# A change to a kernel

A Trainium2 kernel in raw Bass. Each change is traced through the code before it is run; then its result is given, and at the end why.

## The inputs

From the reference program:

~~~python
D_MODEL = 1024
BATCH = 1
SEQ = 256
DEPTH = 2
GRID_W = 64
CTX_LEN = 256
RMS_EPS = 1e-6
N_MOD = 9
D_FF = 2816
POOL_WINDOWS = (2, 4, 8, 16)
POOL_GROUPS = len(POOL_WINDOWS)
POOL_DIM = D_MODEL // 2
POOL_GROUP_DIM = POOL_DIM // POOL_GROUPS
MLA_HEADS = D_MODEL // 128
QK_NOPE_DIM = 64
QK_ROPE_DIM = 32
QK_HEAD_DIM = QK_NOPE_DIM + QK_ROPE_DIM
V_HEAD_DIM = 64
Q_LORA_RANK = 768
KV_LORA_RANK = 256
ROPE_AXIS_DIM = QK_ROPE_DIM // 2
ROPE_THETA = 10000.0
ATTN_SCALE = 1.0 / math.sqrt(QK_HEAD_DIM)
QBLOCK = 128
AB_IN_DIM = POOL_DIM + Q_LORA_RANK + KV_LORA_RANK + QK_ROPE_DIM
AB_OUT_DIM = POOL_DIM + MLA_HEADS * V_HEAD_DIM
CONV_DIM = D_MODEL
CONV_WIDTH = 3
N_EVEN = (DEPTH + 1) // 2
N_ODD = DEPTH // 2
kernel_name = 'hybrid_pool_mla_shortconv_dit_block'
_drawn_inputs = setup_inputs
def setup_inputs(seed: int = 0) -> dict:
    key = jax.random.key(seed)
    ks = jax.random.split(key, 24)
    def nrm(k, shape, scale):
        return jax.random.normal(k, shape, jnp.float32) * scale
    D, F = D_MODEL, D_FF
    return {
        'x': nrm(ks[0], (BATCH, SEQ, D), 1.0),
        'c': nrm(ks[1], (BATCH, D), 1.0),
        'ctx': nrm(ks[2], (BATCH, CTX_LEN, D), 1.0),
        'c_ctx': nrm(ks[3], (D,), 1.0),
        'norm_g': 1.0 + nrm(ks[4], (DEPTH, 3, D), 0.02),
        'w_mod': nrm(ks[5], (DEPTH, D, N_MOD * D), 0.5 * D ** -0.5),
        'b_mod': nrm(ks[6], (DEPTH, N_MOD * D), 0.02),
        'ffn_w_gate': nrm(ks[7], (DEPTH, 2, D, F), D ** -0.5),
        'ffn_w_up': nrm(ks[8], (DEPTH, 2, D, F), D ** -0.5),
        'ffn_w_down': nrm(ks[9], (DEPTH, 2, F, D), F ** -0.5),
        'ab_w_in': nrm(ks[10], (N_EVEN, D, AB_IN_DIM), D ** -0.5),
        'pool_w': nrm(ks[11], (N_EVEN, POOL_GROUPS, POOL_GROUP_DIM, POOL_GROUP_DIM), POOL_GROUP_DIM ** -0.5),
        'pool_scale': 1.0 + nrm(ks[12], (N_EVEN, POOL_DIM), 0.1),
        'q_norm_g': 1.0 + nrm(ks[13], (N_EVEN, Q_LORA_RANK), 0.02),
        'w_uq': nrm(ks[14], (N_EVEN, Q_LORA_RANK, MLA_HEADS * QK_HEAD_DIM), Q_LORA_RANK ** -0.5),
        'kv_norm_g': 1.0 + nrm(ks[15], (N_EVEN, KV_LORA_RANK), 0.02),
        'w_ukv': nrm(ks[16], (N_EVEN, KV_LORA_RANK, MLA_HEADS * (QK_NOPE_DIM + V_HEAD_DIM)), KV_LORA_RANK ** -0.5),
        'ab_w_out': nrm(ks[17], (N_EVEN, AB_OUT_DIM, D), AB_OUT_DIM ** -0.5),
        'conv_w_in': nrm(ks[18], (N_ODD, D, 3 * CONV_DIM), D ** -0.5),
        'conv_w': nrm(ks[19], (N_ODD, CONV_WIDTH, CONV_DIM), CONV_WIDTH ** -0.5),
        'conv_w_out': nrm(ks[20], (N_ODD, CONV_DIM, D), CONV_DIM ** -0.5),
        'final_norm_g': 1.0 + nrm(ks[21], (D,), 0.02),
    }
def setup_inputs(seed=0):
    import zlib
    import numpy as np
    out = dict(_drawn_inputs(seed))
    spreads = {}
    factors = {'ctx': 4.654,
     'norm_g': 3.898,
     'q_norm_g': 8.0,
     'w_uq': 2.669,
     'kv_norm_g': 8.0,
     'final_norm_g': 2.765}
    for name, (base, spread) in spreads.items():
        noise = np.random.default_rng([zlib.crc32(name.encode()), seed]).standard_normal(out[name].shape)
        drawn = base * np.exp(spread * noise) if base else spread * noise
        out[name] = __import__('jax').numpy.asarray(drawn.astype(out[name].dtype))
    for name, factor in factors.items():
        out[name] = (out[name] * factor).astype(out[name].dtype)
    return out
~~~

## The kernel

This version passes the check below. Parts that the changes do not touch are left out, as marked.

~~~python
import numpy as np
import concourse.bass as bass
from concourse import mybir
from contextlib import ExitStack
D, T, FF = 1024, 256, 2816
P = 128
KT = D // P
STEPS = FF // (2 * P)
BLOCK = 3
CH = 2048
RING = 3
MIX_CHUNKS, CONV_CHUNKS = 16, 16
HEADS, NOPE, ROPE, VD = 8, 64, 32, 64
QR, KVR = 768 // P, 256 // P
PAIRS = HEADS // 2
EPS = 1e-6
ATTN_SCALE = 1.0 / float(np.sqrt(NOPE + ROPE))
WINDOWS = (2, 4, 8, 16)
PAD = 8
PW = T + 2 * PAD
LAYERS, NMOD = 2, 9
HALVES = 2 * NMOD
HALF = 512
PARAM = {}
_at = 0
for _name, _n in (("norm_g", LAYERS * 3 * KT), ("b_mod", LAYERS * NMOD * KT), ("pool_scale", 4), ("q_norm_g", QR),
                  ("kv_norm_g", KVR), ("conv_w", 3 * KT), ("final_norm_g", KT), ("cond", 2 * KT)):
    PARAM[_name] = _at
    _at += _n
N_PARAM = _at
PASS = [0, 49, 82, 131]
MIX, CONV = 33, 115
N_CHUNKS = 164
START_HALVES = 4
MOD = {0: (4, 1, (0, 1, 2, 3, 4)), 1: (20, 2, (1, 4)), 2: (28, 2, (1, 4)), 3: (36, 0, ())}
BOTH = MOD[1][0]
TAKEN = {0: 1, "mix": 33, 1: 41, 2: 73, "conv": 105, 3: 113}
def mod_slot(p, position):
    first, ahead, positions = MOD[p]
    return first + ahead + positions.index(position), len(positions)
def ring(n, i=0):
    return n % RING, i + (n // RING + 1)
def conditions(half):
    return 2 if half < BOTH else 1
def mod_ops(half):
    return conditions(half) * KT
def mod_steps_before(half):
    return sum(mod_ops(h) for h in range(START_HALVES, half))
def build(nc, stream, w_mod, x_h, x_g, params, consts, inv_count, out):
    f32, f32r = mybir.dt.float32, mybir.dt.float32r
    ALU, ACT, AX = mybir.AluOpType, mybir.ActivationFunctionType, mybir.AxisListType
    ADD, SUB, MUL = ALU.add, ALU.subtract, ALU.mult
    place = [16512]
    def sb(name, shape, dt, at=None):
        size = 4 * int(np.prod(shape[1:]))
        if at is None:
            at = place[0]
            place[0] += (size + 31) // 32 * 32
        t = nc.alloc_sbuf_tensor_at(name, shape, dt, offset=at)
        where[name] = at
        return t
    where = {}
    raw = sb("raw", [P, RING, CH], f32)
    w_hi = sb("w_hi", [P, RING, CH], f32r)
    w_lo = sb("w_lo", [P, RING, CH], f32r)
    mod_raw = sb("mod_raw", [P, 2, 4, HALF], f32)
    resid = sb("resid", [P, 2, KT, T], f32)
    mod_acc = sb("mod_acc", [P, 2, HALF], f32)
    u_hi = sb("u_hi", [P, KT, 2 * T], f32r)
    u_lo = sb("u_lo", [P, KT, 2 * T], f32r)
    scratch = sb("scratch", [P, KT, T], f32)
    silu = sb("silu", [P, 4 * T], f32)
    prod = sb("prod", [P, 4 * T], f32)
    mix_hi = sb("mix_hi", [P, KT, T], f32r)
    mix_lo = sb("mix_lo", [P, KT, T], f32r)
    kvn_hi = sb("kvn_hi", [P, KVR, 2 * T], f32r)
    kvn_lo = sb("kvn_lo", [P, KVR, 2 * T], f32r)
    region_q = sb("cq", [P, 10 * T], f32)
    region_kv = sb("ckv_region", [P, 8 * T], f32)
    std = sb("std", [P, T], f32)
    rstd = sb("rstd", [P, T], f32)
    par = sb("par", [P, N_PARAM], f32)
    con = sb("con", [P, P + 2 * T], f32)
    ones = sb("ones", [P, P], f32)
    mod_out = sb("mod_out", [P, LAYERS * NMOD * KT, 2], f32)
    gain_scale = sb("gain_scale", [P, KT], f32)
    cond = sb("cond", [P, KT, 2], f32)
    eps = sb("eps", [P, 1], f32)
    table = sb("table", [P, 2], f32)
    stat = sb("stat", [P, 4, 16], f32)
    mod_sum = sb("mod_sum", [P, 4, 2], f32)
    assert place[0] <= nc.sbuf_usable_end, place[0]
    hid_hi = sb("hid_hi", [P, 2 * BLOCK, 2 * T], f32r, where["mix_hi"])
    hid_lo = sb("hid_lo", [P, 2 * BLOCK, 2 * T], f32r, where["mix_hi"] + 16 * BLOCK * T)
    start_mod = [sb(f"start_mod{n}", [P, 4, HALF], f32, at) for n, at in enumerate(
        [where["mod_raw"], where["mod_raw"] + 16 * HALF, where["mix_hi"], where["mix_hi"] + 16 * HALF,
         where["mix_hi"] + 32 * HALF, where["cq"], where["ckv_region"]])]
    start_mod.append(start_mod[1])
    cq = region_q[:, 0:QR * T].rearrange("p (k t) -> p k t", k=QR)
    q_f = sb("q_f", [P, 2 * T], f32, where["cq"])
    rope_a = sb("rope_a", [P, 2 * T], f32, where["cq"] + 8 * T)
    rope_b = sb("rope_b", [P, 2 * T], f32, where["cq"] + 16 * T)
    q_hi = sb("q_hi", [P, 2 * T], f32r, where["cq"] + 24 * T)
    q_lo = sb("q_lo", [P, 2 * T], f32r, where["cq"] + 32 * T)
    ckv = region_kv[:, 0:4 * T].rearrange("p (k t) -> p k t", k=KVR)
    ckv_sq = region_kv[:, 4 * T:8 * T].rearrange("p (k t) -> p k t", k=KVR)
    k_hi = sb("k_hi", [P, 2, 2 * T], f32r, where["ckv_region"])
    k_lo = sb("k_lo", [P, 2, 2 * T], f32r, where["ckv_region"] + 16 * T)
    context_sq = sb("context_sq", [P, KT, T], f32, where["mix_hi"])
    cq_sq = sb("cq_sq", [P, QR, T], f32, where["mix_hi"])
    inv_cnt = sb("inv_cnt", [P, 4, T], f32, where["mix_lo"])
    kv_std = sb("kv_std", [P, 2 * T], f32, where["scratch"])
    kv_rstd = sb("kv_rstd", [P, 2 * T], f32, where["scratch"] + 8 * T)
    kr_f = sb("kr_f", [P, 2 * T], f32, where["scratch"] + 16 * T)
    v_hi = sb("v_hi", [P, 2, 2 * T], f32r, where["scratch"])
    v_lo = sb("v_lo", [P, 2, 2 * T], f32r, where["scratch"] + 16 * T)
    qn_hi = sb("qn_hi", [P, QR, T], f32r, where["resid"] + 4 * KT * T)
    qn_lo = sb("qn_lo", [P, QR, T], f32r, where["resid"] + 4 * KT * T + 4 * QR * T)
    probs = [sb("probs0", [P, 2, 2 * T], f32, where["u_hi"] + 8 * QR * T),
             sb("probs1", [P, 2, 2 * T], f32, where["mod_raw"] + 32 * PW)]
    pt_hi = sb("pt_hi", [P, 2, 4, T], f32r, where["u_lo"])
    pt_lo = sb("pt_lo", [P, 2, 4, T], f32r, where["u_lo"] + 32 * T)
    pad_x = sb("pad_x", [P, 4, PW], f32, where["mod_raw"])
    win2 = sb("win2", [P, 4, PW], f32, where["mod_raw"] + 16 * PW)
    win4 = sb("win4", [P, 3, PW], f32, where["mod_raw"] + 32 * PW)
    win8 = sb("win8", [P, 2, PW], f32, where["mod_raw"] + 44 * PW)
    win16 = sb("win16", [P, 1, PW], f32, where["mod_raw"] + 52 * PW)
    start_row = sb("start_row", [2, 4, HALF], f32, where["silu"])
    p_hi = sb("p_hi", [P, 4, T], f32r, where["silu"])
    p_lo = sb("p_lo", [P, 4, T], f32r, where["silu"] + 16 * T)
    z_pad = sb("z_pad", [P, 2, T + 2], f32, where["scratch"])
    conv_1 = sb("conv_1", [P, 2, T], f32, where["scratch"] + 3072)
    conv_2 = sb("conv_2", [P, 2, T], f32, where["scratch"] + 5120)
    def col(name, k=0, n=1):
        return par[:, PARAM[name] + k:PARAM[name] + k + n]
    def shift(layer, kind, c, k=0, n=1, which=0):
        at = layer * NMOD * KT + (3 * kind + which) * KT + k
        return mod_out[:, at:at + n, c]
    JOINS = [(0, (0, 0)), (1, (0, 0)), (0, (0, 1)), (1, (0, 1)), (0, (0, 2)), (0, (1, 0)), (0, (1, 1)), (0, (1, 2)),
             (0, None)]
    RESULT = {2: 33, 3: 33, 4: 41, 5: 73, 6: 105, 7: 113, 8: 145}
    SQUARED = ((0, 2), (2, 4), (4, 6), (6, 7), (7, 8))
    KIND = [(0, 0), (0, 2), (1, 0), (1, 2)]
    ctx = ExitStack()
    with ctx:
        psum = ctx.enter_context(nc.psum_tensor("psum", [P, 8, 512], f32))
        F_GATE, F_UP, MODB, SSQ = 0, 2, 6, 7
        DOWN = (4, 5, 0, 1, 2, 3, 4, 5)
        GATE, UP = 4, 5
        def sem(name):
            return ctx.enter_context(nc.semaphore(name))
        raw_arrived = [sem(f"raw_arrived{s}") for s in range(RING)]
        hi_ready = sem("hi_ready")
        lo_ready = [sem(f"lo_ready{s}") for s in range(RING)]
        multiplied = sem("multiplied")
        mod_arrived = [sem("mod_arrived0"), sem("mod_arrived1")]
        start_arrived = [sem(f"start_arrived{n}") for n in range(2 * START_HALVES)]
        start_used = sem("start_used")
        start_rows, start_turned = sem("start_rows"), sem("start_turned")
        mod_reduced, mod_summed = sem("mod_reduced"), sem("mod_summed")
        mod_written = sem("mod_written")
        inputs_in = sem("inputs_in")
        context_in = sem("context_in")
        params_in = sem("params_in")
        consts_in = sem("consts_in")
        inv_in = sem("inv_in")
        consts_set = sem("consts_set")
        cond_ready = sem("cond_ready")
        acc_ready, taken, sq_done, ssq_done, std_done, rstd_done = (
            sem(n) for n in ("acc_ready", "taken", "sq_done", "ssq_done", "std_done", "rstd_done"))
        sq_summed = sem("sq_summed")
        t_done, u_hi_done, u_lo_done = sem("t_done"), sem("u_hi_done"), sem("u_lo_done")
        silu_done, prod_done, hid_hi_done, hid_lo_done = (
            sem(n) for n in ("silu_done", "prod_done", "hid_hi_done", "hid_lo_done"))
        dve_step, mod_step, tap_step = sem("dve_step"), sem("mod_step"), sem("tap_step")
        act_step = sem("act_step")
        pool_step = sem("pool_step")
        pad_zeroed, pool_copied, pooled, p_hi_done, p_lo_done = (
            sem(n) for n in ("pad_zeroed", "pool_copied", "pooled", "p_hi_done", "p_lo_done"))
        kv_sq_done, kv_ssq_done, kv_std_done, kv_t_done, kv_hi_done, kv_lo_done = (
            sem(n) for n in ("kv_sq_done", "kv_ssq_done", "kv_std_done", "kv_t_done", "kv_hi_done", "kv_lo_done"))
# ... lines 182 to 187 left out
        v_proj = sem("v_proj")
        scored, neg_max, exp_done, p_normal, p_turned, pt_hi_done, pt_lo_done = (
            sem(n) for n in ("scored", "neg_max", "exp_done", "p_normal", "p_turned", "pt_hi_done", "pt_lo_done"))
        pv_done, attn_hi_done, attn_lo_done = sem("pv_done"), sem("attn_hi_done"), sem("attn_lo_done")
        pool_hi_done, pool_lo_done = sem("pool_hi_done"), sem("pool_lo_done")
        c_copied, z_done, conv_done, conv_hi_done, conv_lo_done = (
            sem(n) for n in ("c_copied", "z_done", "conv_done", "conv_hi_done", "conv_lo_done"))
        stored = sem("stored")
        block = ctx.enter_context(nc.Block())
        def turned_hi(act, r, a):
            for b in range(2):
                n = 4 * r + 2 * a + b
                act.wait_ge(p_turned, n + 1)
                act.activation(pt_hi[:, a, 2 * b:2 * b + 2, :],
                               psum[:, 4 + 2 * a + b, :].rearrange("p (k t) -> p k t", k=2), ACT.Copy).then_inc(pt_hi_done, 1)
        def turned_lo(dve, r, a):
            for b in range(2):
                n = 4 * r + 2 * a + b
                dve.wait_ge(pt_hi_done, n + 1)
                dve.tensor_tensor(pt_lo[:, a, 2 * b:2 * b + 2, :],
                                  psum[:, 4 + 2 * a + b, :].rearrange("p (k t) -> p k t", k=2),
                                  pt_hi[:, a, 2 * b:2 * b + 2, :].bitcast(f32), SUB).then_inc(pt_lo_done, 1)
        @block.sync
        def _(sp):
            def load(n, i=0):
                slot, uses = ring(n, i)
                if n >= RING:
                    sp.wait_ge(lo_ready[slot], uses - 1)
                sp.dma_start(raw[:, slot, :], stream[i * RING + n]).then_inc(raw_arrived[slot], 16)
            def load_start_mod(half):
                for n in (2 * half, 2 * half + 1):
                    if n == 2 * START_HALVES - 1:
                        sp.wait_ge(start_used, 2)
                    sp.dma_start(start_mod[n][:, :, :], w_mod[n]).then_inc(start_arrived[n], 16)
            sp.dma_start(par[:, :], params).then_inc(params_in, 16)
            load_start_mod(0)
            sp.dma_start(resid[:, 0, :, :], x_h).then_inc(inputs_in, 16)
            load_start_mod(1)
            sp.dma_start(con[:, :], consts).then_inc(consts_in, 16)
            load(0)
            load_start_mod(2)
            load(1)
            load_start_mod(3)
            sp.dma_start(resid[:, 1, :, :], x_g).then_inc(context_in, 16)
            load(2)
            for kh in range(2):
                sp.wait_ge(start_used, (1, 2 * START_HALVES)[kh])
                sp.dma_start(mod_raw[:, kh, :, :], w_mod[2 * START_HALVES + kh]).then_inc(mod_arrived[kh], 16)
            with sp.Fori(0, 11) as i:
                for j in range(RING):
                    load(3 + j, i)
            sp.wait_ge(multiplied, MIX)
            sp.dma_start(inv_cnt[:, :, :], inv_count).then_inc(inv_in, 16)
            with sp.Fori(0, 4) as i:
                for j in range(RING):
                    load(36 + j, i)
            sp.wait_ge(p_lo_done, 1)
            sp.wait_ge(p_turned, 4 * PAIRS)
            for kh in range(2):
                sp.dma_start(mod_raw[:, kh, :, :], w_mod[MOD[1][0] * 2 + kh]).then_inc(mod_arrived[kh], 16)
            with sp.Fori(0, 38) as i:
                for j in range(RING):
                    load(48 + j, i)
            for n in (162, 163):
                load(n)
            for j in range(KT // 2):
                sp.wait_ge(t_done, 8 * KT + 2 * j + 2)
                sp.dma_start(out[:, 2 * j:2 * j + 2, :], scratch[:, 2 * j:2 * j + 2, :]).then_inc(stored, 16)
            sp.wait_ge(stored, 16 * (KT // 2))
        @block.scalar
        def _(act):
            def split_hi(n, i=0):
                slot, uses = ring(n, i)
                if n >= RING:
                    act.wait_ge(multiplied, i * RING + (n - RING + 1))
                act.wait_ge(raw_arrived[slot], uses * 16)
                act.activation(w_hi[:, slot, :], raw[:, slot, :], ACT.Copy).then_inc(hi_ready, 1)
            def fetch(func):
                act.activation(table[:, 0:1] if func == ACT.Silu else table[:, 1:2], eps[:, :], func)
            def load_mod(half, kh, i=0, per=1):
                act.wait_ge(mod_step, i * (per * mod_ops(half)) + (mod_steps_before(half) + mod_ops(half) // 2 * (kh + 1)))
                act.dma_start(mod_raw[:, kh, :, :],
                              w_mod[i * (2 * per) + (2 * half + 2 + kh)]).then_inc(mod_arrived[kh], 16)
            def square_stream(e, between=None):
                who = JOINS[e][0]
                if e == 0:
                    act.wait_ge(inputs_in, 16)
                else:
                    act.wait_ge(u_lo_done, KT * e)
                for j, (k, end) in enumerate(SQUARED):
                    if e >= 2:
                        act.wait_ge(taken, RESULT[e] - KT + end)
                    act.activation(scratch[:, k:end, :], resid[:, who, k:end, :], ACT.Square).then_inc(sq_done, 1)
                    if j == 1 and between is not None:
                        split_hi(between)
            def deviation(e):
                act.wait_ge(ssq_done, e + 1)
                if e > 0:
                    act.wait_ge(rstd_done, e)
                act.activation(std[:, :], psum[:, SSQ, 0:T], ACT.Sqrt, bias=eps[:, :],
                               scale=1.0 / D).then_inc(std_done, 1)
            def modulated_hi(e, between=None):
                who, norm = JOINS[e]
                for j in range(KT):
                    act.wait_ge(t_done, KT * e + j + 1)
                    act.activation(u_hi[:, j, who * T:who * T + T], scratch[:, j, :], ACT.Identity,
                                   bias=shift(*norm, who, j)).then_inc(u_hi_done, 1)
                    if j == 3 and between is not None:
                        split_hi(between)
                    if e == 0 and 2 <= j < 7:
                        k, end = SQUARED[j - 2]
                        if k == 0:
                            act.wait_ge(context_in, 16)
                        act.activation(context_sq[:, k:end, :], resid[:, 1, k:end, :], ACT.Square).then_inc(sq_done, 1)
            def silu_gate(p):
                if p == 0:
                    act.activation(silu[:, :].rearrange("p (a t) -> p a t", a=2), psum[:, F_GATE:F_GATE + 2, :],
                                   ACT.Silu).then_inc(silu_done, 1)
                else:
                    act.activation(silu[:, 0:2 * T], psum[:, F_GATE, :], ACT.Silu).then_inc(silu_done, 1)
            def hidden_hi(p, step, i=0):
                act.wait_ge(prod_done, i * BLOCK + (STEPS * p + step + 1))
                width = 2 * T if p == 0 else T
                at = step % BLOCK * 2
                act.activation(hid_hi[:, at:at + 2, 0:width], prod[:, 0:2 * width].rearrange("p (a t) -> p a t", a=2),
                               ACT.Copy).then_inc(hid_hi_done, 1)
            def ffn_pass(p):
                first, ahead, positions = MOD[p]
# ... lines 316 to 318 left out
                    def mod_load(position, kh):
                        if position in positions:
                            half, per = mod_slot(p, position)
                            load_mod(half, kh, i, per)
# ... lines 323 to 364 left out
            def ffn_step0(p):
                act.wait_ge(multiplied, PASS[p] + 1)
                silu_gate(p)
                split_hi(PASS[p] + 3)
                hidden_hi(p, 0)
                split_hi(PASS[p] + 4)
                if MOD[p][1] == 2:
                    for kh in range(2):
                        load_mod(MOD[p][0], kh)
            def pool_copy(i):
                if i > 0:
                    act.wait_ge(multiplied, MIX + i + 1)
                act.activation(pad_x[:, 2 * i:2 * i + 2, PAD:PAD + T],
                               psum[:, 4 + i, :].rearrange("p (a t) -> p a t", a=2), ACT.Copy).then_inc(pool_copied, 1)
            def query_copy(i, chunk, bank):
                act.wait_ge(multiplied, chunk + 1)
                view = psum[:, bank, :].rearrange("p (a t) -> p a t", a=2)
                act.activation(cq[:, 2 * i:2 * i + 2, :], view, ACT.Copy).then_inc(act_step, 1)
                act.activation(cq_sq[:, 2 * i:2 * i + 2, :], view, ACT.Square).then_inc(q_sq_done, 1)
            act.wait_ge(params_in, 16)
# ... lines 385 to 389 left out
            for half in range(START_HALVES):
                act.wait_ge(start_used, 2 * half + 2)
                act.activation(start_row[:, half, :], psum[0:2, half, :], ACT.Copy).then_inc(start_rows, 1)
                if 0 < half < 3:
                    split_hi(half - 1)
# ... lines 395 to 410 left out
            deviation(3)
            split_hi(MIX + 4)
            pool_copy(1)
            modulated_hi(3, MIX + 5)
            query_copy(0, MIX + 2, 2)
            query_copy(1, MIX + 3, 3)
            split_hi(MIX + 6)
            query_copy(2, MIX + 4, 4)
            act.wait_ge(q_ssq_done, 1)
            act.activation(std[:, :], psum[:, SSQ, 0:T], ACT.Sqrt, bias=eps[:, :],
                           scale=1.0 / (QR * P)).then_inc(q_std_done, 1)
            split_hi(MIX + 7)
            act.wait_ge(multiplied, MIX + 6)
            for i, bank in enumerate((6, 0)):
                act.activation(ckv[:, i, :], psum[:, bank, :], ACT.Copy).then_inc(act_step, 1)
                act.activation(ckv_sq[:, i, :], psum[:, bank, :], ACT.Square).then_inc(kv_sq_done, 1)
            for i in range(QR):
                act.wait_ge(q_t_done, i + 1)
                act.activation(qn_hi[:, i, :], cq_sq[:, i, :], ACT.Copy).then_inc(qn_hi_done, 1)
            act.wait_ge(kv_ssq_done, 1)
            act.wait_ge(u_lo_done, 4 * KT)
            act.activation(kv_std[:, :], psum[:, 5, :], ACT.Sqrt, bias=eps[:, :],
                           scale=1.0 / (KVR * P)).then_inc(kv_std_done, 1)
            split_hi(MIX + 8)
            for i in range(KVR):
                act.wait_ge(kv_t_done, i + 1)
                act.activation(kvn_hi[:, i, :], ckv_sq[:, i, :], ACT.Copy).then_inc(kv_hi_done, 1)
            fetch(ACT.Exp)
            act.wait_ge(kr_done, 1)
            act.wait_ge(kv_lo_done, KVR)
            for a in range(2):
                act.activation(k_hi[NOPE:NOPE + ROPE, a, :], kr_f[NOPE:NOPE + ROPE, :],
                               ACT.Copy).then_inc(kr_hi_done, 1)
            def projected_hi(r):
                for a in range(2):
                    act.wait_ge(k_proj, r + 1)
                    act.activation(k_hi[0:NOPE, a, :], psum[a * NOPE:a * NOPE + NOPE, 2, :], ACT.Copy).then_inc(k_hi_done, 1)
                if r == 0:
                    act.wait_ge(multiplied, MIX + 8)
                else:
                    act.wait_ge(v_proj, r)
                act.wait_ge(kr_lo_done, 2)
                act.activation(v_hi[:, r % 2, :], psum[:, 3, :], ACT.Copy).then_inc(v_hi_done, 1)
            def queries_hi(r):
                if r == 0:
                    act.wait_ge(q_proj, 1)
                else:
                    act.wait_ge(multiplied, MIX + 8 + r)
                if r > 0:
                    act.wait_ge(q_lo_done, r)
                act.activation(q_f[0:NOPE, :], psum[0:NOPE, 0, :], ACT.Copy).then_inc(q_nope, 1)
                act.wait_ge(q_nope, r + 1)
                act.wait_ge(q_roped, r + 1)
                act.activation(q_hi[0:NOPE + ROPE, :], q_f[0:NOPE + ROPE, :], ACT.Copy).then_inc(q_hi_done, 1)
            queries_hi(0)
            projected_hi(0)
            act.wait_ge(pooled, 1)
            act.activation(p_hi[:, :, :], win2[:, :, PAD:PAD + T], ACT.Copy).then_inc(p_hi_done, 1)
            split_hi(MIX + 9)
            for r in range(PAIRS):
                for a in range(2):
                    for qt in range(2):
                        n = 4 * r + 2 * a + qt
                        act.wait_ge(neg_max, n + 1)
                        if r > 0:
                            act.wait_ge(p_turned, 4 * (r - 1) + 2 * a + 2)
                        act.activation(probs[a][:, qt, :], psum[:, 4 + 2 * a + qt, :], ACT.Exp,
                                       bias=stat[:, 0, n:n + 1], scale=ATTN_SCALE,
                                       accum_out=stat[:, 1, n:n + 1]).then_inc(exp_done, 1)
                if r + 1 < PAIRS:
                    split_hi(MIX + 10 + r)
                if r + 1 < PAIRS:
                    projected_hi(r + 1)
                for a in range(2):
                    turned_hi(act, r, a)
                if r + 1 < PAIRS:
                    queries_hi(r + 1)
                if r + 2 == PAIRS:
                    split_hi(MIX + 13)
                    act.wait_ge(multiplied, MIX + 12)
                    for g in range(4):
                        act.activation(mix_hi[:, g, :], psum[:, 1 + g // 2, (g % 2) * T:(g % 2) * T + T], ACT.Identity,
                                       scale=col("pool_scale", g)).then_inc(pool_hi_done, 1)
                act.wait_ge(pv_done, r + 1)
                for a in range(2):
                    act.activation(mix_hi[a * VD:a * VD + VD, 4 + r, :], psum[a * VD:a * VD + VD, 3, a * T:a * T + T],
                                   ACT.Copy).then_inc(attn_hi_done, 1)
                if r + 2 == PAIRS:
                    split_hi(MIX + 14)
            for n in range(MIX + 15, MIX + 17):
                split_hi(n)
            fetch(ACT.Sqrt)
            square_stream(4, MIX + 17)
            deviation(4)
            modulated_hi(4)
            split_hi(PASS[1] + 2)
            ffn_step0(1)
            ffn_pass(1)
            square_stream(5)
            deviation(5)
            split_hi(PASS[2] + 1)
            modulated_hi(5)
            split_hi(PASS[2] + 2)
            ffn_step0(2)
            ffn_pass(2)
            square_stream(6)
            deviation(6)
            split_hi(CONV + 1)
            modulated_hi(6)
            split_hi(CONV + 2)
            with act.Fori(0, KT // 2) as i:
                act.wait_ge(multiplied, i * RING + (CONV + 1))
                act.activation(silu[:, 0:2 * T], psum[:, GATE, :], ACT.Copy).then_inc(c_copied, 1)
                split_hi(CONV + 3, i)
                split_hi(CONV + 4, i)
                split_hi(CONV + 5, i)
                act.wait_ge(conv_done, i + 1)
                act.activation(mix_hi[:, bass.ds(i * 2, 2), :], prod[:, 0:2 * T].rearrange("p (a t) -> p a t", a=2),
                               ACT.Copy).then_inc(conv_hi_done, 1)
            for n in range(CONV + 15, CONV + 17):
                split_hi(n)
            fetch(ACT.Sqrt)
            square_stream(7, CONV + 17)
            deviation(7)
            modulated_hi(7)
            split_hi(PASS[3] + 2)
            ffn_step0(3)
            ffn_pass(3)
            square_stream(8)
            deviation(8)
        @block.vector
        def _(dve):
            steps = [0]
            def settle(ins):
                steps[0] += 1
                ins.then_inc(dve_step, 1)
                dve.wait_ge(dve_step, steps[0])
            def split_lo(n, i=0):
                slot, uses = ring(n, i)
                dve.wait_ge(hi_ready, i * RING + (n + 1))
                dve.tensor_tensor(w_lo[:, slot, :], raw[:, slot, :], w_hi[:, slot, :].bitcast(f32),
                                  SUB).then_inc(lo_ready[slot], 1)
            def add_squares(e, k):
                if k in (4, 5):
                    j = k - 3
                    dve.wait_ge(sq_done, len(SQUARED) * e + j + 1)
                    ins = dve.tensor_tensor(scratch[:, 0:2, :], scratch[:, 0:2, :], scratch[:, 2 * j:2 * j + 2, :], ADD)
                    if j == 1:
                        settle(ins)
                    else:
                        ins.then_inc(sq_summed, 1)
            def gather(which):
                first_chunk, norm = {"mix": (MIX + 12, (0, 1)), "conv": (CONV + 12, (1, 1))}[which]
                dve.wait_ge(taken, TAKEN[which])
                for k in range(KT):
                    if k % 2 == 0:
                        dve.wait_ge(multiplied, first_chunk + k // 2 + 1)
                    dve.scalar_tensor_tensor(resid[:, 0, k, :], psum[:, k // 2, k % 2 * T:k % 2 * T + T],
                                             shift(*norm, 0, k, 1, 2), resid[:, 0, k, :], MUL, ADD).then_inc(taken, 1)
                    if which == "mix" and k == 1:
                        split_lo(MIX + 15)
                    add_squares({"mix": 4, "conv": 7}[which], k)
            def gather_down(p, k, i=0, last=False):
# ... lines 574 to 591 left out
            def inverse_rms(e):
                dve.wait_ge(std_done, e + 1)
                dve.reciprocal(rstd[:, :], std[:, :]).then_inc(rstd_done, 1)
            def modulate(e):
# ... lines 596 to 608 left out
                def scaled(j):
                    dve.scalar_tensor_tensor(scratch[:, j, :], resid[:, who, j, :], gain[:, j:j + 1],
                                             rstd[:, :], MUL, MUL).then_inc(t_done, 1)
                scaled(0)
                for j in range(KT):
# ... lines 614 to 619 left out
                    dve.scalar_tensor_tensor(u_lo[:, j, at], scratch[:, j, :], shift(*norm, who, j),
                                             u_hi[:, j, at].bitcast(f32), ADD, SUB).then_inc(u_lo_done, 1)
            def write_mod(half, i=0, per=1):
                done = i * per + (half - START_HALVES + 1)
                dve.wait_ge(mod_reduced, done)
                for c in range(conditions(half)):
                    last = dve.reduce_sum(mod_sum[:, :, c], psum[:, MODB + c, :].rearrange("p (k q) -> p k q", k=4), AX.X)
                last.then_inc(mod_summed, 1)
                dve.wait_ge(mod_summed, done)
                for c in range(conditions(half)):
                    last = dve.tensor_tensor(mod_out[:, bass.ds(i * (4 * per) + half * 4, 4), c], mod_sum[:, :, c],
                                             par[:, bass.ds(i * (4 * per) + (half * 4 + PARAM["b_mod"]), 4)], ADD)
                last.then_inc(mod_written, 1)
                dve.wait_ge(mod_written, i * per + (half - START_HALVES + 2))
            def sum_mod(half, i=0, per=1):
                base, conds = mod_steps_before(half), conditions(half)
                for kt in range(KT):
# ... lines 637 to 639 left out
                    for c in range(conds):
                        at = base + kt * conds + c
                        w = mod_raw[:, kh, k, :]
                        if kt == 0:
                            ins = dve.tensor_scalar(mod_acc[:, c, :], w, cond[:, kt, c:c + 1], None, MUL)
# ... lines 645 to 663 left out
            def ffn_pass(p):
                first, ahead, positions = MOD[p]
                b = PASS[p] + 2
                with dve.Fori(0, 3) as i:
                    k = i * 3
                    def split(j):
                        if p > 0 and (b + j) % RING == 1:
                            split_lo(b + j, k)
                    def modulation(position):
                        if position in positions:
                            half, per = mod_slot(p, position)
                            write_mod(half - 1, i, per)
                            sum_mod(half, i, per)
# ... lines 677 to 731 left out
            settle(dve.reciprocal(rstd[:, :], std[:, :]))
            for i in range(QR):
                dve.scalar_tensor_tensor(cq_sq[:, i, :], cq[:, i, :], col("q_norm_g", i), rstd[:, :],
                                         MUL, MUL).then_inc(q_t_done, 1)
# ... lines 736 to 751 left out
            def projected_lo(r):
                for a in range(2):
                    dve.wait_ge(k_hi_done, 2 * r + 2)
                    dve.tensor_tensor(k_lo[0:NOPE, a, :], psum[a * NOPE:a * NOPE + NOPE, 2, :], k_hi[0:NOPE, a, :].bitcast(f32),
                                      SUB).then_inc(k_lo_done, 1)
                dve.wait_ge(v_hi_done, r + 1)
                dve.tensor_tensor(v_lo[:, r % 2, :], psum[:, 3, :], v_hi[:, r % 2, :].bitcast(f32),
                                  SUB).then_inc(v_lo_done, 1)
            def queries_lo(r):
                if r == 0:
                    dve.wait_ge(q_proj, 1)
                else:
                    dve.wait_ge(multiplied, MIX + 8 + r)
                dve.tensor_tensor(rope_a[rope_rows, :], psum[rope_rows, 0, :], con[rope_rows, P:P + 2 * T], MUL)
                settle(dve.tensor_tensor(rope_b[rope_rows, :], psum[swap_rows, 0, :], con[swap_rows, P:P + 2 * T], MUL))
                dve.tensor_tensor(q_f[rope_rows, :], rope_a[rope_rows, :], rope_b[rope_rows, :],
                                  ADD).then_inc(q_roped, 1)
                dve.wait_ge(q_hi_done, r + 1)
                dve.tensor_tensor(q_lo[0:NOPE + ROPE, :], q_f[0:NOPE + ROPE, :], q_hi[0:NOPE + ROPE, :].bitcast(f32),
                                  SUB).then_inc(q_lo_done, 1)
            queries_lo(0)
            projected_lo(0)
            for r in range(PAIRS):
                for n in range(4 * r, 4 * r + 4):
                    dve.wait_ge(scored, n + 1)
# ... lines 777 to 779 left out
                for a in range(2):
                    for qt in range(2):
                        n = 4 * r + 2 * a + qt
                        dve.wait_ge(exp_done, n + 1)
                        settle(dve.reciprocal(stat[:, 3, n:n + 1], stat[:, 1, n:n + 1]))
                        dve.tensor_scalar(probs[a][:, qt, :], probs[a][:, qt, :], stat[:, 3, n:n + 1], None,
                                          MUL).then_inc(p_normal, 1)
                if r + 1 < PAIRS:
                    projected_lo(r + 1)
                for a in range(2):
                    turned_lo(dve, r, a)
                if r + 1 < PAIRS:
                    queries_lo(r + 1)
                if r + 2 == PAIRS:
                    for g in range(4):
                        dve.wait_ge(pool_hi_done, g // 2 * 2 + 2)
# ... lines 796 to 822 left out
                def tap(a, d):
                    return par[:, bass.ds(i * 6 + (PARAM["conv_w"] + 3 * a + d), 1)]
# ... lines 825 to 844 left out
            modulate(8)
        @block.gpsimd
        def _(pool):
            steps = [0]
            def settle(ins):
                steps[0] += 1
                ins.then_inc(pool_step, 1)
                pool.wait_ge(pool_step, steps[0])
            def split_lo(n, i=0):
                slot, uses = ring(n, i)
                pool.wait_ge(hi_ready, i * RING + (n + 1))
                pool.tensor_tensor(w_lo[:, slot, :], raw[:, slot, :], w_hi[:, slot, :].bitcast(f32),
                                   SUB).then_inc(lo_ready[slot], 1)
            def add_squares(e):
                pool.wait_ge(sq_done, len(SQUARED) * (e + 1))
                settle(pool.tensor_tensor(scratch[:, 0:4, :], scratch[:, 0:4, :], scratch[:, 4:8, :], ADD))
                pool.tensor_tensor(scratch[:, 0:2, :], scratch[:, 0:2, :], scratch[:, 2:4, :], ADD).then_inc(sq_summed, 1)
            def pass_lo(p):
                split_lo(PASS[p] + 3)
                split_lo(PASS[p] + 4)
                with pool.Fori(0, 9) as i:
                    for n in range(PASS[p] + 5, PASS[p] + 8):
                        if p == 0 or n % RING != 1:
                            split_lo(n, i)
                for n in range(PASS[p] + 32, min(PASS[p] + 35, N_CHUNKS)):
                    split_lo(n)
            add_squares(0)
            for n in range(RING):
                split_lo(n)
            pass_lo(0)
            pool.wait_ge(mod_step, mod_steps_before(BOTH))
            pool.memset(pad_x[:, :, :], 0.0).then_inc(pad_zeroed, 1)
            split_lo(MIX + 2)
            add_squares(3)
            for n in range(MIX + 3, MIX + 8):
                split_lo(n)
            for i in range(QR):
                pool.wait_ge(qn_hi_done, i + 1)
                pool.tensor_tensor(qn_lo[:, i, :], cq_sq[:, i, :], qn_hi[:, i, :].bitcast(f32),
                                  SUB).then_inc(qn_lo_done, 1)
            for i in range(KVR):
                pool.wait_ge(kv_hi_done, i + 1)
                pool.tensor_tensor(kvn_lo[:, i, :], ckv_sq[:, i, :], kvn_hi[:, i, :].bitcast(f32),
                                   SUB).then_inc(kv_lo_done, 1)
            split_lo(MIX + 8)
            pool.wait_ge(pool_copied, 2)
            settle(pool.tensor_tensor(win2[:, :, 1:PW], pad_x[:, :, 0:PW - 1], pad_x[:, :, 1:PW], ADD))
            settle(pool.tensor_tensor(win4[:, :, 2:PW - 1], win2[:, 1:4, 1:PW - 2], win2[:, 1:4, 3:PW], ADD))
            settle(pool.tensor_tensor(win8[:, :, 4:PW - 3], win4[:, 1:3, 2:PW - 5], win4[:, 1:3, 6:PW - 1], ADD))
            settle(pool.tensor_tensor(win16[:, :, 8:PW - 7], win8[:, 1:2, 4:PW - 11], win8[:, 1:2, 12:PW - 3], ADD))
            pool.wait_ge(inv_in, 16)
            inner = slice(PAD, PAD + T)
            for g, w in enumerate((win2[:, 0, :], win4[:, 0, :], win8[:, 0, :], win16[:, 0, :])):
                last = pool.tensor_tensor(win2[:, g, inner], w[:, inner], inv_cnt[:, g, :], MUL)
            settle(last)
            pool.tensor_tensor(win2[:, :, inner], win2[:, :, inner], pad_x[:, :, inner], SUB).then_inc(pooled, 1)
            pool.wait_ge(p_hi_done, 1)
            pool.tensor_tensor(p_lo[:, :, :], win2[:, :, inner], p_hi[:, :, :].bitcast(f32), SUB).then_inc(p_lo_done, 1)
            split_lo(MIX + 9)
            for n in range(MIX + 10, MIX + 19):
                if n != MIX + 15:
                    split_lo(n)
            pass_lo(1)
            split_lo(PASS[2] + 2)
            pass_lo(2)
            for n in range(CONV + 2, CONV + 6):
                split_lo(n)
            with pool.Fori(0, 3) as i:
                for j in range(RING):
                    split_lo(CONV + 6 + j, i)
            for n in range(CONV + 15, CONV + 19):
                split_lo(n)
            pass_lo(3)
        @block.tensor
        def _(pe):
            def three(out, w_at, x_at, first, last, shared=False, start=None):
                begin = first if start is None else start
                pe.matmul(out, w_at[0], x_at[0], start=begin, stop=False, skip_group_check=shared)
                pe.matmul(out, w_at[0], x_at[1], start=False, stop=False, skip_group_check=shared)
                return pe.matmul(out, w_at[1], x_at[0], start=False, stop=last, skip_group_check=shared)
            def weights(slot, at):
                return w_hi[:, slot, at:at + P], w_lo[:, slot, at:at + P]
            def arrived(n, i=0):
                slot, uses = ring(n, i)
                pe.wait_ge(lo_ready[slot], uses)
                return slot
            def stream_in(k, who, width=T):
                at = slice(who * T, who * T + width)
                return u_hi[:, k, at], u_lo[:, k, at]
            def project(n, bank, who, i=0, fresh=None):
                slot = arrived(n, i)
                if fresh is None:
                    for a in range(2):
                        for k in range(KT):
                            last = three(psum[:, bank, a * T:a * T + T], weights(slot, k * 256 + a * P),
                                         stream_in(k, who), k == 0, k == KT - 1)
                else:
                    for k in range(KT):
                        pe.wait_ge(u_lo_done, KT * fresh + k + 1)
                        for a in range(2):
                            last = three(psum[:, bank, a * T:a * T + T], weights(slot, k * 256 + a * P),
                                         stream_in(k, who), k == 0, k == KT - 1, True, k == 0 and a == 0)
                last.then_inc(multiplied, 1)
            def ffn_project(p, n, bank, i=0, fresh=None):
                if p > 0:
                    project(n, bank, 0, i, fresh)
                    return
                slot = arrived(n, i)
                for a in range(2):
                    for k in range(KT):
                        last = three(psum[:, bank + a, :], weights(slot, k * 256 + a * P), stream_in(k, 0, 2 * T),
                                     k == 0, k == KT - 1)
                last.then_inc(multiplied, 1)
            def down(p, n, tiles, i=0, middle=None):
                width = 2 * T if p == 0 else T
                step = STEPS * p + (3 if tiles == 6 else STEPS)
# ... lines 961 to 992 left out
            def sum_squares(e):
                pe.wait_ge(sq_summed, e + 1)
                tiles = (0, 1) if e in (0, 1, 3) else (0, 1, 6, 7)
                for j in tiles:
                    if j >= 6:
                        pe.wait_ge(sq_done, len(SQUARED) * e + j - 2)
                    last = pe.matmul(psum[:, SSQ, 0:T], ones[:, :], (context_sq if e == 1 else scratch)[:, j, :],
                                     start=j == 0, stop=j == tiles[-1])
                last.then_inc(ssq_done, 1)
            def reduce_mod(half, i=0, per=1):
                pe.wait_ge(mod_step, i * (per * mod_ops(half)) + mod_steps_before(half + 1))
                for c in range(conditions(half)):
                    for k in range(4):
                        last = pe.transpose(psum[:, MODB + c, k * P:k * P + P], mod_acc[:, c, k * P:k * P + P], con[:, 0:P])
                last.then_inc(mod_reduced, 1)
            def ffn_step0(p, fresh):
                project(PASS[p], F_GATE, 0, fresh=fresh)
                project(PASS[p] + 1, F_UP, 0)
            def ffn_step(p, b, step, i=0, c=0):
                pe.wait_ge(silu_done, i * BLOCK + (STEPS * p + step))
                if step == 3:
                    pe.wait_ge(taken, i * KT + (TAKEN[p] + 4))
                ffn_project(p, b, F_GATE, i * 3 if step < STEPS - 1 else 0)
                pe.wait_ge(prod_done, i * BLOCK + (STEPS * p + step))
                if step == 3:
                    pe.wait_ge(taken, i * KT + (TAKEN[p] + 6))
                ffn_project(p, b + 1, F_UP, i * 3 if step < STEPS - 1 else 0)
# ... lines 1020 to 1023 left out
                    def reduced(position):
                        if position in positions:
                            half, per = mod_slot(p, position)
                            reduce_mod(half - 1, i, per)
# ... lines 1028 to 1082 left out
            for a, bank in enumerate((6, 0)):
# ... lines 1084 to 1086 left out
                if a == 0:
                    for i in range(QR):
                        if i % 2 == 0:
                            pe.wait_ge(q_sq_done, i // 2 + 1)
                        q_last = pe.matmul(psum[:, SSQ, 0:T], ones[:, :], cq_sq[:, i, :], start=i == 0, stop=i == QR - 1)
                    q_last.then_inc(q_ssq_done, 1)
            last.then_inc(multiplied, 1)
# ... lines 1094 to 1103 left out
            def project_pair(r):
                slot = arrived(MIX + 7 + r)
                kv_at = QR * 256
                if r == 0:
                    pe.wait_ge(kv_lo_done, KVR)
# ... lines 1109 to 1126 left out
            def project_queries(r):
                slot = arrived(MIX + 7 + r)
                if r > 0:
                    pe.wait_ge(q_lo_done, r)
                for a in range(2):
                    for k in range(QR):
                        if r == 0 and a == 0:
                            pe.wait_ge(qn_lo_done, k + 1)
                        last = three(psum[:, 0, a * T:a * T + T], weights(slot, k * 256 + a * P),
                                     (qn_hi[:, k, :], qn_lo[:, k, :]), k == 0, k == QR - 1)
                last.then_inc(q_proj if r == 0 else multiplied, 1)
            def score_pair(r):
# ... lines 1139 to 1151 left out
            def turn_pair(r):
                for a in range(2):
                    pe.wait_ge(p_normal, 4 * r + 2 * a + 2)
                    for b in range(2):
                        for kt in range(2):
                            for qt in range(2):
                                at = kt * T + qt * P
                                key = (2 * b + kt) * P
                                last = pe.transpose(psum[:, 4 + 2 * a + b, at:at + P], probs[a][:, qt, key:key + P],
                                                    con[:, 0:P])
                        last.then_inc(p_turned, 1)
            def attend_pair(r):
                pe.wait_ge(v_lo_done, min(r + 2, PAIRS))
                for a in range(2):
                    for kt in range(4):
                        pe.wait_ge(pt_lo_done, 4 * r + 2 * a + kt // 2 + 1)
                        last = three(psum[:, 3, a * T:a * T + T],
                                     (v_hi[:, r % 2, kt * P:kt * P + P], v_lo[:, r % 2, kt * P:kt * P + P]),
                                     (pt_hi[:, a, kt, :], pt_lo[:, a, kt, :]), kt == 0, kt == 3)
                last.then_inc(pv_done, 1)
# ... lines 1172 to 1187 left out
            score_pair(0)
            for r in range(PAIRS):
                if r + 1 < PAIRS:
                    project_pair(r + 1)
                    turn_pair(r)
                    project_queries(r + 1)
                    attend_pair(r)
                    if r + 2 == PAIRS:
                        slot = arrived(MIX + 11)
                        pe.wait_ge(p_lo_done, 1)
                        pe.wait_ge(k_lo_done, 2 * PAIRS)
                        for g in range(4):
                            last = three(psum[:, 1 + g // 2, (g % 2) * T:(g % 2) * T + T], weights(slot, g * P),
                                         (p_hi[:, g, :], p_lo[:, g, :]), True, True)
                        last.then_inc(multiplied, 1)
                    score_pair(r + 1)
# ... lines 1204 to 1233 left out
def _tiles(a):
    return a.reshape(a.shape[0] // P, P, a.shape[1]).transpose(1, 0, 2)
def _ffn_chunks(gate, up, down):
    gate, up, down = _tiles(gate), _tiles(up), _tiles(down)
    chunks = []
    for block in range(0, STEPS, BLOCK):
        last = min(block + BLOCK, STEPS)
        for s in range(block, last):
            chunks += [w[:, :, 256 * s:256 * s + 256].reshape(P, CH) for w in (gate, up)]
        w = down[:, 2 * block:2 * last].reshape(P, 2 * (last - block), KT, P).transpose(0, 2, 1, 3).reshape(P, -1)
        chunks += [w[:, c:c + CH] for c in range(0, w.shape[1], CH)]
    return chunks
def _column_chunks(w):
    w = _tiles(w)
    return [np.ascontiguousarray(w[:, :, c:c + 256]).reshape(P, CH) for c in range(0, w.shape[2], 256)]
def _padded(w):
    w = w.reshape(P, -1)
    return np.concatenate([w, np.zeros((P, CH - w.shape[1]), w.dtype)], axis=1)
def _swap(w):
    return np.concatenate([w[..., 8:16], w[..., 0:8], w[..., 24:32], w[..., 16:24]], axis=-1)
def kernel(**inputs):
# ... lines 1255 to 1259 left out
    kr = _tiles(np.concatenate([np.zeros((D, NOPE), w_in.dtype), kr_in, _swap(kr_in)], axis=1))
    w_uq = a["w_uq"][0].reshape(QR * P, HEADS, NOPE + ROPE)
    w_uq = np.concatenate([w_uq, _swap(w_uq[:, :, NOPE:])], axis=2)
    w_ukv = a["w_ukv"][0].reshape(KVR * P, HEADS, NOPE + VD)
    heads = []
    for r in range(PAIRS):
        q = _tiles(w_uq[:, 2 * r:2 * r + 2].reshape(QR * P, 256)).reshape(P, QR * 256)
        pair = w_ukv[:, 2 * r:2 * r + 2]
        pair = np.stack([pair[:, :, :NOPE], pair[:, :, NOPE:]], axis=1)
# ... lines 1269 to 1284 left out
    def feature_major(x):
        return np.ascontiguousarray(x.reshape(T, KT, P).transpose(2, 1, 0))
    def columns(v):
        return v.reshape(-1, P).T
# ... lines 1289 to 1311 left out
    aps = [nc.dram_tensor(k, v.shape, mybir.dt.from_np(v.dtype), kind="ExternalInput").ap() for k, v in arrays.items()]
    result = nc.dram_tensor("out_h", (P, KT, T), mybir.dt.float32, kind="ExternalOutput").ap()
# ... lines 1314 to 1317 left out
~~~

## The check

Each version is built for the chip and then run in the instruction-level simulator with its race detector on. The run must end, and the outputs must be finite and agree with the reference within bounds. A version can fail by a data race, a semaphore race, a deadlock, NaN or inf, wrong values, a read of memory that it has not written, or a refusal by the build. The simulator fills memory that was never written with NaN and refuses most reads of bytes that still belong to an earlier tile.

## Change 1, to the kernel above

~~~diff
--- before.py
+++ after.py
@@ -116,8 +116,8 @@
     v_lo = sb("v_lo", [P, 2, 2 * T], f32r, where["scratch"] + 16 * T)
     qn_hi = sb("qn_hi", [P, QR, T], f32r, where["resid"] + 4 * KT * T)
     qn_lo = sb("qn_lo", [P, QR, T], f32r, where["resid"] + 4 * KT * T + 4 * QR * T)
-    probs = [sb("probs0", [P, 2, 2 * T], f32, where["u_hi"] + 8 * QR * T),
-             sb("probs1", [P, 2, 2 * T], f32, where["mod_raw"] + 32 * PW)]
+    probs = [sb("probs0", [P, 2, 2 * T], f32, where["u_hi"]),
+             sb("probs1", [P, 2, 2 * T], f32, where["u_hi"] + 16 * T)]
     pt_hi = sb("pt_hi", [P, 2, 4, T], f32r, where["u_lo"])
     pt_lo = sb("pt_lo", [P, 2, 4, T], f32r, where["u_lo"] + 32 * T)
     pad_x = sb("pad_x", [P, 4, PW], f32, where["mod_raw"])
@@ -242,7 +242,6 @@
                 for j in range(RING):
                     load(36 + j, i)
             sp.wait_ge(p_lo_done, 1)
-            sp.wait_ge(p_turned, 4 * PAIRS)
             for kh in range(2):
                 sp.dma_start(mod_raw[:, kh, :, :], w_mod[MOD[1][0] * 2 + kh]).then_inc(mod_arrived[kh], 16)
             with sp.Fori(0, 38) as i:
@@ -464,8 +463,6 @@
                 act.activation(q_hi[0:NOPE + ROPE, :], q_f[0:NOPE + ROPE, :], ACT.Copy).then_inc(q_hi_done, 1)
             queries_hi(0)
             projected_hi(0)
-            act.wait_ge(pooled, 1)
-            act.activation(p_hi[:, :, :], win2[:, :, PAD:PAD + T], ACT.Copy).then_inc(p_hi_done, 1)
             split_hi(MIX + 9)
             for r in range(PAIRS):
                 for a in range(2):
@@ -495,6 +492,9 @@
                 for a in range(2):
                     act.activation(mix_hi[a * VD:a * VD + VD, 4 + r, :], psum[a * VD:a * VD + VD, 3, a * T:a * T + T],
                                    ACT.Copy).then_inc(attn_hi_done, 1)
+                if r == 0:
+                    act.wait_ge(pooled, 1)
+                    act.activation(p_hi[:, :, :], win2[:, :, PAD:PAD + T], ACT.Copy).then_inc(p_hi_done, 1)
                 if r + 2 == PAIRS:
                     split_hi(MIX + 14)
             for n in range(MIX + 15, MIX + 17):
@@ -898,10 +898,11 @@
                 last = pool.tensor_tensor(win2[:, g, inner], w[:, inner], inv_cnt[:, g, :], MUL)
             settle(last)
             pool.tensor_tensor(win2[:, :, inner], win2[:, :, inner], pad_x[:, :, inner], SUB).then_inc(pooled, 1)
+            split_lo(MIX + 9)
+            split_lo(MIX + 10)
             pool.wait_ge(p_hi_done, 1)
             pool.tensor_tensor(p_lo[:, :, :], win2[:, :, inner], p_hi[:, :, :].bitcast(f32), SUB).then_inc(p_lo_done, 1)
-            split_lo(MIX + 9)
-            for n in range(MIX + 10, MIX + 19):
+            for n in range(MIX + 11, MIX + 19):
                 if n != MIX + 15:
                     split_lo(n)
             pass_lo(1)
~~~

### Trace

1. Hunks in order.
 - `probs0` moves from `u_hi`+12288 to `u_hi`+0. `probs1` moves from `mod_raw`+32*PW to `u_hi`+4096.
 - Sync drops `sp.wait_ge(p_turned, 4 * PAIRS)` before the two `mod_raw` loads of w_mod[40], w_mod[41].
 - Scalar drops `wait_ge(pooled, 1)` and the `p_hi` copy before the pair loop.
 - Scalar regains both at the end of trip r = 0, after the `attn_hi_done` copies.
 - GpSimd issues `split_lo(MIX + 9)` and `split_lo(MIX + 10)` before `wait_ge(p_hi_done, 1)`; the later loop starts at MIX + 11.

2. Sizes. `u_hi` is [P, 8, 512] f32r, 16384 bytes per partition, 2048 per k tile. Each probs buffer is 2*512*4 = 4096 bytes. They take bytes 0..4095 and 4096..8191, which are k tiles 0-1 and 2-3. They do not overlap each other. `pt_hi` and `pt_lo` lie in `u_lo`, and `qn_hi`/`qn_lo` lie in `resid` and `mod_acc`. No other printed name is placed on `u_hi`. No new space is allocated.

3. Is `u_hi` still being read when the first Exp writes tiles 0..3? The readers are the PE projections through `stream_in` and the DVE `u_lo` subtraction. The Exp waits on `act.wait_ge(neg_max, n + 1)`. DVE reaches that after `dve.wait_ge(scored, n + 1)`, and PE signals `scored` in `score_pair`, called after the mix projections. Matmuls start and complete in program order according to the Trainium skill's TensorE page, so the `scored` increment covers the earlier reads. The DVE reads signalled `u_lo_done`, and ACT itself waited `u_lo_done, 4 * KT` before `kv_std`. Later PE operands in the loop include `kvn`, `qn`, `p_hi`, `v_hi` and `pt_hi`; none is `u_hi`. The body of `project_pair` is partly left out, but its printed wait is on `kv_lo_done`, the `kvn` operand. The old `probs0` already occupied tiles 6 and 7 under this same chain, and every projection reads all eight k tiles.

4. Reuse between pairs. At r = 1, a = 0 the Exp waits `p_turned` >= 2, and at a = 1 it waits for 4. Those are the two increments per head of `turn_pair(0)`. At r = 3, a = 1 the wait is 12. Turning in turn follows `p_normal`, so the in-place DVE scaling is covered too.

5. The next writer of `u_hi` is `modulated_hi(4)` on ACT. ACT's `turned_hi(3, a)` waited for `p_turned` up to 16, so the last transposes have read the probs. That writer fills columns 0..T of all eight tiles before pass 1 reads them. Columns T..2T keep old probs bytes, but passes above 0 call `project(n, bank, 0, ...)`, which reads only `0:T`.

6. The dropped `p_turned` wait guarded `probs1` in `mod_raw`, and that buffer is gone. What remains there is `pad_x`, `win2`, `win4`, `win8` and `win16`. Are all their accesses finished at `p_lo_done` = 1?
 - The adds that read `pad_x` through `win8` are each settled. The four inverse-count products read `win16` and are followed by `settle(last)`.
 - The last product's increment is one thing; the subtraction behind it signals `pooled`, and ACT reads `win2` only after that.
 - `p_lo` waits `p_hi_done`, so ACT's read is over, and `p_lo`'s own read ends with `p_lo_done`. A GpSimd increment comes when all eight cores are done, per the GPSIMD page of the Trainium skill, and each core serves its own partitions, so a core's earlier reads precede its later one.
 The two DMAs therefore land on bytes with no live reader.

7. Could the earlier DMAs meet the wrong wait on `mod_arrived`? Before `pad_x` was zeroed GpSimd waited `mod_step, mod_steps_before(BOTH)`, so DVE had consumed every earlier half. `p_lo_done` lies behind that. ACT's next `load_mod` of this buffer waits on `mod_step` counts that need half 20 to have been summed. No two increments compete. `sum_mod` has left-out lines, but its order is unchanged.

8. The removed `pooled` wait also kept Exp from overwriting `win4`/`win8`/`win16` through old `probs1`. With `probs1` in `u_hi` this hazard is absent. `p_hi` lands in `silu` and `p_lo` in `prod`; printed attention code has no other user of either. PE reads them only behind `pe.wait_ge(p_lo_done, 1)` at r = 2. `mix_lo` tiles 0..3 hold `inv_cnt`; the attention outputs go to tiles 4 + r, clear of those 4096 bytes, and the pool part follows chunk MIX + 11.

9. Deadlock, GpSimd first. `split_lo(42)` needs hi_ready 43, from ACT's `split_hi(42)` before the loop, which waits multiplied 40 = MIX + 7. `split_lo(43)` needs `split_hi(43)`, issued inside r = 0 after the four Exps, waiting multiplied 41 = MIX + 8, which pair 0's value projection gives (ACT waits for that same count in `projected_hi(0)`). Both precede the moved `p_hi`, so neither GpSimd wait hangs on `p_hi_done`. Under the old order with the moved copy, chunk 42 would have been held until after r = 0; it is now free of it.

10. Does ACT reach `wait_ge(pooled, 1)` at r = 0? It needs `pv_done` 1. PE runs `project_pair(1)` with chunk 41, whose `split_lo(MIX + 8)` comes before `pooled`, then `turn_pair(0)`, `project_queries(1)`, `attend_pair(0)`. The last waits `v_lo_done` 2, from `projected_lo(1)`, fed by ACT's `projected_hi(1)` in r = 0. `pt_lo_done` follows `turned_hi(0)`. Nothing here needs `p_lo` or chunk 42. `pooled` itself needs `pool_copied` 2 and `inv_in`, both earlier.

11. Later trips. r = 1 needs chunk 42, r = 2 needs chunk 43 in `project_pair(3)`; both are split already. PE then needs chunk 44 = MIX + 11: ACT's `split_hi(44)` in r = 1 waits multiplied 42, given by `project_queries(1)`, and GpSimd does its `split_lo` after `p_lo`. `split_hi(45)` in r = 2 waits 43, and `split_hi(46)` waits 44 from `project_queries(3)`. GpSimd then continues with 45, 46, 47, skips 48 (DVE's) and ends at 51: each chunk is split once.

12. Sync. Loads 36..47 come before the `p_lo_done` wait; load 43 needs chunk 40's low part, load 44 needs 41, both before `pooled`. Chunk 48 is first wanted by `split_hi(MIX + 15)` after the loop, so the wait closes no cycle. ACT still issues high parts in ascending order, so `hi_ready` counts keep their meaning.

13. Operands: the moved copy is SBUF to SBUF, and the transposes still read f32 probs with the f32 identity. No PSUM access moved banks.

14. Weighing: no fault found. The riskiest new access is the `mod_raw` prefetch during attention, closed by `sp.wait_ge(p_lo_done, 1)` now that `probs1` has left that buffer. Next comes Exp on `u_hi` tiles 0..3, closed by `wait_ge(neg_max, n + 1)`. The forecast is a pass, with a small remainder for left-out lines.

Verdict before the run: it passes the check (chance of passing: 94 in 100).

### Result

The version passed the check.

## Why change 1 passed

A near version failed with a data race:

~~~text
RaceCondition: Single-core race (core 0)
WRITE(probs1_105) without proper synchronization with prior op READ(win4_110) which is Pool instruction #63, but this WRITE is only synchronized with Pool instructions through #59.
Prior Instruction I-3592 :  PL TensorTensor wait:S[pool_step]>=4 out=[dt.float32@win8_111_set+4:[[544, 128], [272, 2], [1, 265]]] in=[dt.float32@win4_110_set+274:[[816, 128], [272, 2], [1, 265]], dt.float32@win4_110_set+278:[[816, 128], [272, 2], [1, 265]]] op=AluOpType.add  update:S[pool_step]++1
[cut]
~~~

From that version to this one:

~~~diff
--- before.py
+++ after.py
@@ -117,6 +117,6 @@
     qn_hi = sb("qn_hi", [P, QR, T], f32r, where["resid"] + 4 * KT * T)
     qn_lo = sb("qn_lo", [P, QR, T], f32r, where["resid"] + 4 * KT * T + 4 * QR * T)
-    probs = [sb("probs0", [P, 2, 2 * T], f32, where["u_hi"] + 8 * QR * T),
-             sb("probs1", [P, 2, 2 * T], f32, where["mod_raw"] + 32 * PW)]
+    probs = [sb("probs0", [P, 2, 2 * T], f32, where["u_hi"]),
+             sb("probs1", [P, 2, 2 * T], f32, where["u_hi"] + 16 * T)]
     pt_hi = sb("pt_hi", [P, 2, 4, T], f32r, where["u_lo"])
     pt_lo = sb("pt_lo", [P, 2, 4, T], f32r, where["u_lo"] + 32 * T)
@@ -243,5 +243,4 @@
                     load(36 + j, i)
             sp.wait_ge(p_lo_done, 1)
-            sp.wait_ge(p_turned, 4 * PAIRS)
             for kh in range(2):
                 sp.dma_start(mod_raw[:, kh, :, :], w_mod[MOD[1][0] * 2 + kh]).then_inc(mod_arrived[kh], 16)
~~~

The change could most easily have broken at the `Exp` writes into `probs[a]`. The passing kernel kept `probs1` at `where["mod_raw"] + 32 * PW`, bytes 8704 to 12799 of `mod_raw`. That covers `win4` (8704 to 11967) and the first 832 bytes of `win8`. What protected them there was `act.wait_ge(pooled, 1)` ahead of the pair loop on the scalar engine. The change removes it from that place.

The near version removes it too but leaves `probs1` in `mod_raw`. Its message names exactly this pair: a WRITE of `probs1_105` against the READ of `win4_110` in I-3592, the add that forms `win8`. The write is synchronized with Pool instructions only through #59, while the read is #63.

In this version `where["u_hi"] + 16 * T` puts `probs1` on `u_hi` k tiles 2 and 3, with no window buffer there. The earlier readers of those tiles finish before `act.wait_ge(neg_max, n + 1)` passes, because `neg_max` follows `scored`, and the Trainium skill's TensorE page has matmuls complete in program order. The `score_pair` and `neg_max` lines are not printed, so that link is likely; the simulator run agrees with it. The deciding rule, from the message, is that a write must be synchronized with earlier reads of the same bytes.

On a chip. No chip run of this version is shown, and a pass in the simulator leaves that open.

The trace in hindsight. The forecast was right. Step 8 decided it: it names the hazard that the near version hit and closes it by the move to `u_hi`, with step 3 covering the new place. Step 8 is false in one detail: "overwriting `win4`/`win8`/`win16` through old `probs1`". `win16` starts at 52*272 = 14144, while old `probs1` ended at 12800, so only `win4` and the first 832 bytes of `win8` were exposed. Step 6 is also false in one detail: of the four inverse-count products only the last reads `win16`; the others read `win2`, `win4` and `win8`, and its conclusion stands. Steps 3 and 10 lean on left-out lines (`score_pair`, the `neg_max` code, `project_pair`), and step 7 on `sum_mod`. The result settles these doubts for the simulator.

To carry over. When a wait is moved later on an engine, list every write between its old and new place and check whether any target is an alias of a buffer the wait guarded; if the alias is moved instead, compute its new byte range and find the wait that ends the last read there.
